# A change to a kernel

A Trainium2 kernel in Tile for eight cores. Each change is traced through the code before it is run; then its result is given, and at the end why.

## The inputs

From the reference program:

~~~python
D_MODEL = 1024
BATCH = 1
SEQ = 1024
DEPTH = 1
CTX_LEN = 256
GRID_W = 64
HG_DK = 128
HG_DV = 128
HG_HEADS = (D_MODEL // 2) // HG_DV
ML_DK = 128
ML_DV = 128
ML_HEADS = (D_MODEL // 2) // ML_DV
HG_KW = HG_HEADS * HG_DK
HG_VW = HG_HEADS * HG_DV
ML_KW = ML_HEADS * ML_DK
ML_VW = ML_HEADS * ML_DV
MIX_WIDTH = HG_VW + ML_VW
HG_CHUNK = 32
ML_CHUNK = 64
CONV_K = 3
N_EXPERTS = 16
EC_CAPACITY = 2
EXPERT_FF = 1024
NORM_EPS = 1e-6
HG_Q = 0
HG_I = HG_Q + HG_KW
HG_G = HG_I + HG_VW
HG_FF = HG_G + HG_VW
ML_Q = HG_FF + 2 * HG_KW
ML_V = ML_Q + 2 * ML_KW
ML_O = ML_V + ML_VW
ML_GATES = ML_O + ML_VW
PROJ_OUT = ML_GATES + 4 * ML_HEADS
kernel_name = "hgrn2_mlstm_ec_moe_diffusion_block"
_drawn_inputs = setup_float32
def setup_float32(seed: int = 0) -> dict:
    key = jax.random.key(0)
    ks = jax.random.split(key, 24)
    f32 = jnp.float32
    nrm = lambda k, shape, s: s * jax.random.normal(k, shape, f32)
    D = D_MODEL
    gate_base = jnp.stack([jnp.zeros((ML_HEADS,), f32), jnp.linspace(3.0, 6.0, ML_HEADS, dtype=f32)])
    ml_gate_b = (jnp.broadcast_to(gate_base, (DEPTH, 2, 2, ML_HEADS)) + nrm(ks[10], (DEPTH, 2, 2, ML_HEADS), 0.1)).reshape(DEPTH, 4 * ML_HEADS)
    return {
        "x": nrm(ks[0], (BATCH, SEQ, D), 1.0),
        "c": nrm(ks[1], (BATCH, D), 1.0),
        "ctx": nrm(ks[2], (BATCH, CTX_LEN, D), 1.0),
        "c_ctx": nrm(ks[3], (D,), 1.0),
        "ada_w": nrm(ks[4], (DEPTH, D, 6 * D), 0.5 * D ** -0.5),
        "ada_b": nrm(ks[5], (DEPTH, 6 * D), 0.02),
        "norm1_w": 1.0 + nrm(ks[6], (DEPTH, D), 0.02),
        "w_in": nrm(ks[7], (DEPTH, D, PROJ_OUT), D ** -0.5),
        "conv_w": nrm(ks[8], (DEPTH, CONV_K, CONV_K, 2 * ML_KW), 1.0 / CONV_K),
        "conv_b": nrm(ks[9], (DEPTH, 2 * ML_KW), 0.02),
        "hg_lb_logits": nrm(ks[11], (DEPTH + 1, 2, HG_KW), 0.5),
        "ml_gate_b": ml_gate_b,
        "hg_norm_w": 1.0 + nrm(ks[12], (DEPTH, HG_VW), 0.02),
        "ml_norm_w": 1.0 + nrm(ks[13], (DEPTH, ML_VW), 0.02),
        "w_out": nrm(ks[14], (DEPTH, MIX_WIDTH, D), MIX_WIDTH ** -0.5),
        "norm2_w": 1.0 + nrm(ks[15], (DEPTH, D), 0.02),
        "router_w": nrm(ks[16], (DEPTH, D, N_EXPERTS), D ** -0.5),
        "exp_w_gate": nrm(ks[17], (DEPTH, N_EXPERTS, D, EXPERT_FF), D ** -0.5),
        "exp_w_up": nrm(ks[18], (DEPTH, N_EXPERTS, D, EXPERT_FF), D ** -0.5),
        "exp_w_down": nrm(ks[19], (DEPTH, N_EXPERTS, EXPERT_FF, D), EXPERT_FF ** -0.5),
        "final_norm_w": 1.0 + nrm(ks[20], (D,), 0.02),
    }
def setup_float32(seed=0):
    import zlib
    import numpy as np
    out = dict(_drawn_inputs(seed))
    spreads = {}
    factors = {'ctx': 4.72,
     'c_ctx': 4.098,
     'ada_b': 3.038,
     'norm1_w': 8.0,
     'conv_b': 64.0,
     'hg_lb_logits': 8.0,
     'hg_norm_w': 8.0,
     'ml_norm_w': 64.0,
     'norm2_w': 8.0,
     'final_norm_w': 8.555,
     'conv_w': 3.255}
    for name, (base, spread) in spreads.items():
        noise = np.random.default_rng([zlib.crc32(name.encode()), seed]).standard_normal(out[name].shape)
        drawn = base * np.exp(spread * noise) if base else spread * noise
        out[name] = __import__('jax').numpy.asarray(drawn.astype(out[name].dtype))
    for name, factor in factors.items():
        out[name] = (out[name] * factor).astype(out[name].dtype)
    return out
def setup_inputs():
    return {k: jnp.asarray(v).astype(jnp.bfloat16) for k, v in setup_float32(0).items()}
~~~

## The kernel

This version passes the check below. Parts that the changes do not touch are left out, as marked.

~~~python
import math
import concourse.bass as bass
from concourse import mybir
from concourse.kernels.custom_comms.mesh import (
    tile_mesh_allgather_device,
    tile_mesh_alltoall_device,
)
from concourse.libnrt import PhysicalAddress
from concourse.replica_groups import get_dma_mask_from_physical, logical_to_physical_core_id
G = [list(range(8))]
AF = mybir.ActivationFunctionType
ALU = mybir.AluOpType
BF = mybir.dt.bfloat16
F32 = mybir.dt.float32
I32 = mybir.dt.int32
U16 = mybir.dt.uint16
HF = mybir.dt.float16
AX = mybir.AxisListType
LN_S = math.log(128.0 ** -0.5 * 0.25)
EPS = 1e-6
def input_shard_spec():
    e = (None, ("core_a", "core_b", "hbm"), None, None)
    return {"exp_w_gate": e, "exp_w_up": e, "exp_w_down": e}
def kernel(tc, ins, outs):
    nc = tc.nc
    V, S, T, P, Y = nc.vector, nc.scalar, nc.tensor, nc.gpsimd, nc.sync
    pid = nc.partition_id()
# ... lines 28 to 36 left out
    ):
        def ps(name, shape=(128, 512), dt=F32):
            return psp.tile(list(shape), dt, name=name, tag="ps")
        def psl(name, shape=(128, 512), dt=F32):
            return plp.tile(list(shape), dt, name=name, tag="pl")
        def ld(out, in_):
            tc.keep_in_program_order(Y.dma_start(out=out, in_=in_))
        def pin(i_):
            tc.keep_in_program_order(i_)
        class Traced:
            def __init__(self, engine):
                self.engine = engine
            def __getattr__(self, name):
                return lambda *a_, **k_: pin(getattr(self.engine, name)(*a_, **k_))
# ... lines 51 to 54 left out
        ifr = cst.tile([128, 128], F32, name="ifr")
        jfr = cst.tile([128, 128], F32, name="jfr")
        iint = s1.tile([128, 128], I32, name="iint")
        jint = s1.tile([128, 128], I32, name="jint")
# ... lines 59 to 62 left out
        idf = cst.tile([128, 128], F32, name="idf")
        pin(V.tensor_tensor(out=idf[:], in0=ifr[:], in1=jfr[:], op=ALU.is_equal))
        ij = cst.tile([128, 2, 128], BF, name="ij")
# ... lines 66 to 68 left out
        idhc = cst.tile([128, 128], HF, name="idhc")
        idh = idhc[:]
        tmpc = s1.tile([128, 128], F32, name="tmpc")
        pin(V.tensor_tensor(out=tmpc[:], in0=ifr[:], in1=jfr[:], op=ALU.add))
        pin(V.tensor_scalar(out=revb, in0=tmpc[:], scalar1=127.0, scalar2=None, op0=ALU.is_equal))
        perm = s1.tile([128, 128], BF, name="perm")
        pin(V.tensor_copy(perm[:], ij[:, bass.ds(dirn, 1), :].rearrange("p o n -> p (o n)")))
        onesb = s1.tile([128, 512], BF, name="onesb")
        pin(V.memset(onesb[:], 1.0))
        neg = cst.tile([128, 8], F32, name="neg")
        pin(V.memset(neg[:], -0.5))
        vT = cst.tile([128, 128], F32, name="vT")
        m1g = cst.tile([128, 8, 6], F32, name="m1g")
        scb = cst.tile([128, 8, 2], HF, name="scb")
        def condition():
            vps = ps("vps", (128, 16), BF)
            T.transpose(vps[:], rowsA[:], idb[0:16, 0:16])
            cth = cst.tile([128, 16], F32, name="cth")
            pin(S.activation(cth[:], vps[:], AF.Tanh, scale=0.5))
            pin(V.scalar_tensor_tensor(out=cth[:], in0=cth[:], scalar=1.0, in1=vps[:], op0=ALU.add, op1=ALU.mult))
            pin(V.tensor_scalar(out=scb[:], in0=cth[:].rearrange("p (v k) -> p k v", v=2), scalar1=0.5, scalar2=None, op0=ALU.mult))
        def start_modulation():
            m1p = ps("m1p", (128, 4))
            for blk in range(2):
                for k in range(8):
                    T.matmul(m1p[:, 2 * blk:2 * blk + 2], lhsT=ada1[:, k, blk * 128:blk * 128 + 128], rhs=scb[:, k, :],
                             start=(k == 0), stop=(k == 7))
            pin(V.tensor_copy(m1s[:, 0:4], m1p[:]))
            tile_mesh_allgather_device(tc, m1g[:], m1s[:], "R p f -> S p R f", replica_groups=G)
        rowsA = cst.tile([16, 128], BF, name="rowsA")
        rowsB = cst.tile([58, 128], BF, name="rowsB")
        rowsC = cst.tile([36, 128], BF, name="rowsC")
        ld(out=rowsA[0:8, :], in_=ins["c"][0, :].rearrange("(r p) -> r p", p=128))
        ld(out=rowsA[8:16, :], in_=ins["c_ctx"][:].rearrange("(r p) -> r p", p=128))
        ada1 = s1.tile([128, 8, 256], BF, name="ada1")
# ... lines 104 to 107 left out
        xs = sx.tile([128, 10, 1024], BF, name="xs", offset=0)
        def load_block(s):
            if s < 2:
                blk = dirn * (1 - 2 * s) + s
                src = ins["ctx"][0, bass.ds(blk * 128, 128), :]
            else:
                c = s - 2
                blk = dirn * (7 - 2 * c) + c
                src = ins["x"][0, bass.ds(blk * 128, 128), :]
            ld(out=xs[:, s, :], in_=src)
        kT = sa.tile([128, 9, 128], HF, name="kT")
        sb = sa.tile([128, 8, 128], BF, name="sb")
        pm = sa.tile([128, 10, 128], HF, name="pm")
# ... lines 121 to 131 left out
        m1s = cst.tile([128, 6], F32, name="m1s")
        gate1 = cst.tile([128, 6], F32, name="gate1")
        ss = s1.tile([128, 2, 2], F32, name="ss")
# ... lines 135 to 141 left out
        pin(V.tensor_tensor(out=ss[:, 0, :], in0=ss[:, 0, :], in1=ss[:, 1, :], op=ALU.add))
        pin(V.tensor_scalar(out=ss[:, 0, :], in0=ss[:, 0, :], scalar1=1.0 / 1024, scalar2=EPS, op0=ALU.mult, op1=ALU.add))
        P.tensor_tensor(out=m1s[:, 4:6], in0=ss[:, 0, :], in1=neg[:, 0:2], op=ALU.pow)
# ... lines 145 to 148 left out
        wt = sa.tile([128, 8, 912], BF, name="wt")
        win = ins["w_in"][0].rearrange("(k p) n -> p k n", p=128)
        CQ, CF, CMQ, CMK, CI, CMV, CG, CGO = 0, 128, 256, 384, 512, 640, 768, 784
# ... lines 152 to 157 left out
        ada2 = sa.tile([128, 8, 512], BF, name="ada2")
# ... lines 159 to 169 left out
        gbias = s1.tile([128, 16], BF, name="gbias")
        ld(out=gbias[:], in_=ins["ml_gate_b"][0, :].partition_broadcast(128))
        m2s = cst.tile([128, 4], F32, name="m2s")
# ... lines 173 to 176 left out
        acol = cst.tile([128, 2, 8], F32, name="acol")
        bcol = cst.tile([128, 2, 8], F32, name="bcol")
# ... lines 179 to 194 left out
        u = sa.tile([128, 8, 1280], HF, name="u")
# ... lines 196 to 212 left out
        tri = s1.tile([128, 128], F32, name="tri")
        V.tensor_tensor(out=tri[:], in0=ifr[:], in1=jfr[:], op=ALU.is_ge)
        onesf = cst.tile([128, 128], F32, name="onesf")
        V.memset(onesf[:], 1.0)
        bigm = s1.tile([128, 128], BF, name="bigm")
        pin(P.tensor_scalar(out=bigm[:], in0=tri[:], scalar1=-1e30, scalar2=1e30, op0=ALU.mult, op1=ALU.add))
        xint = s1.tile([128, 128], I32, name="xint")
        V.tensor_tensor(out=xint[:], in0=iint[:], in1=jint[:], op=ALU.bitwise_xor)
        xm = s1.tile([128, 128], F32, name="xm")
        pin(P.tensor_copy(xm[:], xint[:]))
        P.tensor_tensor(out=xm[:], in0=xm[:], in1=tri[:], op=ALU.mult)
        masks = {}
        mk_ = s1.tile([128, 128], U16, name="mask0")
# ... lines 226 to 228 left out
        for b in (1, 2, 4, 8, 16):
            ge[b] = s1.tile([128, 128], U16, name=f"mask_ge{b}")
# ... lines 231 to 235 left out
        onesw = cst.tile([128, 2, 128], BF, name="onesw")
        V.memset(onesw[:, 0, :], 1.0)
        V.memset(onesw[:, 1, :], 0.5)
        sel3 = cst.tile([96, 16], BF, name="sel3")
        for i in range(3):
            V.tensor_copy(sel3[32 * i:32 * i + 32, :], idb[32 * i:32 * i + 32, 32 * i:32 * i + 16])
        rkc = cst.tile([128, 8], BF, name="rkc")
# ... lines 243 to 245 left out
        order_pe = [True]
        def mm(out, lhsT, rhs, start=True, stop=True):
            i_ = T.matmul(out, lhsT=lhsT, rhs=rhs, start=start, stop=stop)
            if order_pe[0]:
                pin(i_)
        def tr(out, in_, ident):
            i_ = T.transpose(out, in_, ident)
            if order_pe[0]:
                pin(i_)
        def warm(n):
            wp = ps("warm")
            for _ in range(n):
                mm(wp[:], lhsT=onesw[:, 0, :], rhs=g2b[:, 0:512])
        def proj(col, t0, t1, name):
            p_ = ps(name)
            for k in range(8):
                mm(p_[:, 0:t1 - t0], lhsT=wt[:, k, col:col + 128], rhs=u[:, k, t0:t1], start=(k == 0), stop=(k == 7))
            return p_
        lbc = cst.tile([128, 4], F32, name="lbc")
        V.tensor_tensor(out=lbc[:, 0:1], in0=vT[:, 56:57], in1=vT[:, 57:58], op=ALU.subtract)
        S.activation(lbc[:, 1:2], lbc[:, 0:1], AF.Tanh, scale=0.5)
        c2 = cst.tile([128, 4], F32, name="c2")
        V.tensor_scalar(out=c2[:, 0:1], in0=lbc[:, 1:2], scalar1=-0.25, scalar2=0.25, op0=ALU.mult, op1=ALU.add)
        V.tensor_scalar(out=c2[:, 1:2], in0=c2[:, 0:1], scalar1=-1.0, scalar2=None, op0=ALU.mult)
        V.tensor_scalar(out=c2[:, 2:3], in0=c2[:, 0:1], scalar1=-1.0, scalar2=1.0, op0=ALU.mult, op1=ALU.add)
        V.tensor_scalar(out=c2[:, 3:4], in0=c2[:, 0:1], scalar1=0.5, scalar2=None, op0=ALU.mult)
        ff = s1.tile([128, 1280], F32, name="ff")
        kt = s1.tile([128, 1280], HF, name="kt")
        for (t0, t1) in ((0, 256), (256, 768), (768, 1280)):
            zp = proj(CF, t0, t1, "zp")
            tf = scr.tile([128, 512], F32, name="tf", tag="scr")[:, 0:t1 - t0]
# ... lines 277 to 279 left out
        q2 = s1.tile([128, 1024], HF, name="q2")
        qt = s1.tile([128, 1024], HF, name="qt")
        for hf in range(2):
# ... lines 283 to 285 left out
            tq = scr.tile([128, 512], F32, name="tq", tag="scr")
# ... lines 287 to 289 left out
        ssb = s1.tile([128, 8, 128], BF, name="ssb")
        V.memset(ssb[:], 0.0)
        tots = {1: ff}
        for b in (1, 2, 4, 8, 16, 32, 64):
            tots[2 * b] = s1.tile([128, 1280 // (2 * b)], F32, name=f"tot{2 * b}")
        def evac_scores(sp, hf, b):
            V.copy_predicated(ssb[:, 4 * hf:4 * hf + 4, :], masks[b][:].unsqueeze(1).to_broadcast([128, 4, 128]),
                              sp[:].rearrange("p (c n) -> p c n", c=4))
# ... lines 298 to 343 left out
        m2g = cst.tile([128, 8, 4], F32, name="m2g")
        fnw = cst.tile([128, 128], BF, name="fnw")
        rw = cst.tile([128, 8, 16], BF, name="rw")
        wo = wts.tile([128, 8, 1024], BF, name="wo", offset=32768)
        xo = wtb.tile([128, 1024], BF, name="xo")
        wg = wts.tile([128, 2, 8, 1024], BF, name="wg", offset=0)
        wu0 = wtb.tile([128, 8, 1024], BF, name="wu0")
# ... lines 351 to 356 left out
        gate2 = cst.tile([128, 4], F32, name="gate2")
# ... lines 358 to 366 left out
        cws = s1.tile([128, 20], F32, name="cws")
        cwt = s1.tile([128, 2, 2, 9], F32, name="cwt")
        cd = sx.tile([128, 20, 128], BF, name="cd", offset=0)
        pads = [sx.tile([128, 18, 66], HF, name=f"pad{a}", offset=5120 + a * 2400) for a in range(2)]
        cpad = sx.tile([128, 258], HF, name="cpad", offset=9920)
        hv = s1.tile([128, 10, 128], HF, name="hv")
        mv = s1.tile([128, 10, 129], HF, name="mv")
        V.memset(mv[:, :, 128:129], 1.0)
        gts = s1.tile([128, 10, 16], F32, name="gts")
        sndA = s1.tile([128, 8, 128], BF, name="sndA")
        sndB = s1.tile([128, 8, 256], BF, name="sndB")
        def slot_of(c):
            return dirn * (7 - 2 * c) + c
        def token_major(s):
            n = 272 if s < 2 else 400
            vp = ps("vp")
            for k in range(8):
                mm(vp[:, 0:n], lhsT=u[:, k, s * 128:s * 128 + 128], rhs=wt[:, k, CI:CI + n], start=(k == 0), stop=(k == 7))
            S.activation(hv[:, s, :], vp[:, 0:128], AF.Copy)
            S.activation(mv[:, s, 0:128], vp[:, 128:256], AF.Copy)
            S.activation(gts[:, s, :], vp[:, 256:272], AF.Copy)
            if s >= 2:
                S.activation(sndB[:, bass.ds(slot_of(s - 2), 1), 128:256].rearrange("p o n -> p (o n)"), vp[:, 272:400], AF.Copy)
        def conv_proj(a, hf):
            kp = ps("kp")
            for k in range(8):
                mm(kp[:], lhsT=wt[:, k, (CMQ, CMK)[a]:(CMQ, CMK)[a] + 128], rhs=u[:, k, 256 + 512 * hf:768 + 512 * hf],
                   start=(k == 0), stop=(k == 7))
                if k == 3:
                    yield
            S.activation(pads[a][:, 1 + 8 * hf:9 + 8 * hf, 1:65], kp[:].rearrange("p (r c) -> p r c", c=64), AF.Copy)
            yield
# ... lines 399 to 421 left out
        gi = s1.tile([128, 10], F32, name="gi")
        gf = s1.tile([128, 10], F32, name="gf")
        gcl = dirn * 8 + head
        V.tensor_tensor(out=gts[:], in0=gts[:], in1=gbias[:].unsqueeze(1).to_broadcast([128, 10, 16]), op=ALU.add)
        V.tensor_copy(gi[:], gts[:, :, bass.ds(gcl, 1)].rearrange("p s o -> p (s o)"))
        V.tensor_copy(gf[:], gts[:, :, bass.ds(gcl + 4, 1)].rearrange("p s o -> p (s o)"))
        ga = s1.tile([128, 10], F32, name="ga")
# ... lines 429 to 431 left out
        lf = s1.tile([128, 10], F32, name="lf")
        V.scalar_tensor_tensor(out=lf[:], in0=gf[:], scalar=0.0, in1=ga[:], op0=ALU.min, op1=ALU.subtract)
        ce = s1.tile([128, 11], F32, name="ce")
        V.memset(ce[:, 0:1], 0.0)
        V.tensor_tensor_scan(out=ce[:, 1:11], data0=onesf[:, 0:10], data1=lf[:], initial=0.0, op0=ALU.mult, op1=ALU.add)
        bcum = s1.tile([128, 10], F32, name="bcum")
        gg = s1.tile([128, 10], F32, name="gg")
        gsc = s1.tile([128, 10], F32, name="gsc")
        gT = s1.tile([10, 128], F32, name="gT")
        lm = s1.tile([10, 128], F32, name="lm")
        cr = s1.tile([1, 11], F32, name="cr")
        crs = s1.tile([1, 10], F32, name="crs")
        cc = s1.tile([10, 1], F32, name="cc")
        mend = s1.tile([128, 11], F32, name="mend")
        mrow = s1.tile([10, 128], F32, name="mrow")
# ... lines 447 to 449 left out
        em = s1.tile([128, 10], F32, name="em")
        ems = s1.tile([128, 8], F32, name="ems")
        PAIRS = (0, 7, 1, 6, 2, 5, 3, 4)
        wk = s1.tile([128, 10], F32, name="wk")
        ws = s1.tile([128, 10], F32, name="ws")
        wi = s1.tile([10, 128], BF, name="wi")
# ... lines 456 to 510 left out
        cfs = [s1.tile([128, 129], F32, name=f"cf{i}") for i in range(4)]
        sfs = [t_[:, 0:128] for t_ in cfs]
        rB = wtb.tile([128, 8, 256], BF, name="rB")
# ... lines 514 to 549 left out
        mq = s1.tile([128, 1024], HF, name="mq")
        mk = s1.tile([128, 1280], HF, name="mk")
        mqk = [mq, mk]
        tc_ = sx.tile([128, 256], F32, name="tcv", offset=10496)
        tcs = [sx.tile([128, 512], F32, name=f"tcx{i}", offset=11520 + 2048 * i) for i in range(2)]
        def ctx_proj():
            kp = proj(CMK, 0, 256, "kp")
            S.activation(cpad[:, 1:257], kp[:, 0:256], AF.Copy)
        def ctx_conv():
            yc = ps("yc")
            for j in range(3):
                mm(yc[:, 0:256], lhsT=cd[:, 9 + 3 + j, :], rhs=cpad[:, j:j + 256], start=(j == 0), stop=False)
            mm(yc[:, 0:256], lhsT=cd[:, 19, :], rhs=onesb[:, 0:256], start=False, stop=True)
            S.activation(tc_[:, 0:256], yc[:, 0:256], AF.Tanh, scale=0.5)
            V.scalar_tensor_tensor(out=mk[:, 0:256], in0=tc_[:, 0:256], scalar=1.0, in1=yc[:, 0:256], op0=ALU.add, op1=ALU.mult)
        def taps(a, hf):
            part = (q2 if a else kt)[:, 512 * hf:512 * hf + 512]
            pv = part.rearrange("p (r c) -> p r c", c=64)
            for t in range(4):
                i, j = t // 3, t % 3
                src = pads[a][:, 8 * hf + i:8 * hf + i + 8, j:j + 64]
                if t == 0:
                    V.tensor_scalar(out=pv, in0=src, scalar1=cws[:, 9 * a:9 * a + 1], scalar2=cws[:, 18 + a:19 + a], op0=ALU.mult, op1=ALU.add)
                else:
                    V.scalar_tensor_tensor(out=pv, in0=src, scalar=cws[:, 9 * a + t:9 * a + t + 1], in1=pv, op0=ALU.mult, op1=ALU.add)
            return part
# ... lines 576 to 592 left out
        mkT = sx.tile([128, 9, 128], BF, name="mkT", offset=15616)
        cb = sx.tile([128, 8, 129], BF, name="cb", offset=17920)
# ... lines 595 to 653 left out
        mod2 = cst.tile([128, 32], F32, name="mod2")
        V.tensor_tensor(out=mod2[:], in0=m2g[:].rearrange("p r f -> p (r f)"), in1=vT[:, 24:56], op=ALU.add)
        a2c = cst.tile([128, 8], F32, name="a2c")
        V.scalar_tensor_tensor(out=a2c[:], in0=mod2[:, 16:24], scalar=1.0, in1=vT[:, 58:66], op0=ALU.add, op1=ALU.mult)
        b2c = mod2[:, 8:16]
        modb = cst.tile([128, 32], BF, name="modb")
        V.tensor_copy(modb[:], mod2[:])
        g1b = s1.tile([128, 1024], BF, name="g1b")
        g2b = wtb.tile([128, 1024], BF, name="g2b")
# ... lines 663 to 669 left out
        nw = cst.tile([128, 8], F32, name="nw")
        V.tensor_scalar(out=nw[:, 0:4], in0=vT[:, 66:70], scalar1=0.5 * math.sqrt(128.0), scalar2=None, op0=ALU.mult)
        V.tensor_scalar(out=nw[:, 4:8], in0=vT[:, 70:74], scalar1=0.5, scalar2=None, op0=ALU.mult)
# ... lines 673 to 676 left out
        wrs = s1.tile([128, 16], HF, name="wrs")
        wrg = cst.tile([128, 8, 16], HF, name="wrg")
        P.tensor_copy(wrow, wo[:, bass.ds(pid, 1), :].rearrange("p o n -> p (o n)"))
        def fold(engine, ks):
            for k in ks:
                yield engine.tensor_tensor(out=woh[:, k, :], in0=wo[:, k, :], in1=g1b[:], op=ALU.mult)
        for _ in fold(P, range(3)):
            pass
        rwa = cst.tile([128, 8, 16], HF, name="rwa")
# ... lines 686 to 690 left out
        rwg = cst.tile([128, 8, 16], HF, name="rwg")
        V.tensor_tensor(out=rwg[:], in0=rwa[:], in1=mod2[:, 0:8].unsqueeze(2).to_broadcast([128, 8, 16]), op=ALU.mult)
        rbias = cst.tile([128, 16], F32, name="rbias")
# ... lines 694 to 718 left out
        V, S = Traced(V), Traced(S)
# ... lines 720 to 724 left out
        sth = s1.tile([128, 4], F32, name="sth")
        xps = [psl(f"xp{hf}") for hf in range(2)]
        nums, dens = [], []
        def decays(hf):
            wbp = ps("wbp")
            for c in range(4 * hf, 4 * hf + 4):
                mm(wbp[:, (c % 4) * 128:(c % 4) * 128 + 128], lhsT=idb[0:10, c + 2:c + 3].to_broadcast([10, 128]), rhs=wi[:])
            return wbp
        def weigh(hf, wbp):
            V.tensor_tensor(out=wq[:, 512 * hf:512 * hf + 512], in0=mq[:, 512 * hf:512 * hf + 512], in1=wbp[:], op=ALU.mult)
        def scores(hf):
            scp = ps("scp")
            for c in range(4 * hf, 4 * hf + 4):
                s = c + 2
                mm(scp[:, (c % 4) * 128:(c % 4) * 128 + 128], lhsT=mk[:, s * 128:s * 128 + 128], rhs=mq[:, c * 128:c * 128 + 128])
            return scp
        def mask(hf, scp):
            V.tensor_tensor(out=pt[:, 512 * hf:512 * hf + 512], in0=pex[:, 512 * hf:512 * hf + 512], in1=scp[:], op=ALU.mult)
        wbp0 = decays(0)
# ... lines 744 to 764 left out
        S.activation(gA4, g_in, AF.Tanh, scale=0.5)
        S.activation(wrs[:], wrp[:, 0:16], AF.Copy)
        tile_mesh_allgather_device(tc, wrg[:], wrs[:], "R p f -> S p R f", replica_groups=G)
        next(m_)
        weigh(1, wbp1)
        next(m_)
        spare = scores(1)
        mask(1, spare)
        for hf in range(2):
            nump = ps("nump")
            nums.append(nump)
        denp = ps("denp")
        for c in (0, 1, 2, 3, 7, 6, 5, 4):
# ... lines 778 to 780 left out
            lq = wq[:, c * 128:c * 128 + 128]
            mm(nump[:, o0:o0 + 128], lhsT=lt, rhs=mv[:, c + 2, 0:128], start=True, stop=False)
            mm(nump[:, o0:o0 + 128], lhsT=lq, rhs=cb[:, c, 0:128], start=False, stop=True)
            mm(denp[:, at:at + 1], lhsT=lt, rhs=mv[:, c + 2, 128:129], start=True, stop=False)
            mm(denp[:, at:at + 1], lhsT=lq, rhs=cb[:, c, 128:129], start=False, stop=True)
        V, S = freeV, freeS
        rden = s1.tile([128, 8], F32, name="rden")
        def inverse():
            pin(S.activation(rden[:], denp[:, 0:8], AF.Abs))
            pin(V.tensor_tensor(out=rden[:], in0=rden[:], in1=ems[:], op=ALU.max))
            pin(V.reciprocal(rden[:], rden[:]))
        def heads_out(hf):
            for i_ in range(4):
                at = 4 * hf + (i_ // 2) * 2
                pick = dirn if i_ % 2 == 0 else 1 - dirn
                dst = sndA[:, PAIRS[4 * hf + i_], :]
                src = nums[hf][:].rearrange("p (c n) -> p c n", c=4)[:, (i_ // 2) * 2:(i_ // 2) * 2 + 2, :][:, bass.ds(pick, 1), :].rearrange("p o n -> p (o n)")
                by = rden[:, at:at + 2][:, bass.ds(pick, 1)]
                if hf == 0:
                    pin(S.activation(dst, src, AF.Copy, scale=by))
                else:
                    pin(V.tensor_scalar(out=dst, in0=src, scalar1=by, scalar2=None, op0=ALU.mult))
        for h in range(4):
            pin(S.activation(ff[:, 512 + h * 128:640 + h * 128], h3[:, h, :], AF.Square, accum_out=sth[:, h:h + 1]))
        P.tensor_scalar(out=sth[:], in0=sth[:], scalar1=128 * EPS, scalar2=None, op0=ALU.add)
        P.tensor_tensor(out=sth[:], in0=sth[:], in1=neg[:, 0:4], op=ALU.pow)
        pin(V.scalar_tensor_tensor(out=gA4, in0=gA4, scalar=1.0, in1=g_in, op0=ALU.add, op1=ALU.mult))
# ... lines 808 to 814 left out
        for k in range(8):
            tr(xop[:, k * 128:k * 128 + 128], xo[:, k * 128:k * 128 + 128], idb)
        mm(wrp[:].rearrange("p (h n) -> p h n", h=4), lhsT=revb, rhs=rB[:, 1::2, 128:256], start=True, stop=True)
        for _ in range(3):
            mm(denp[:], lhsT=onesw[:, 0, :], rhs=g2b[:, 0:512])
        pin(S.activation(gB, wrp[:], AF.Tanh, scale=0.5))
        epsl = cst.tile([128, 2], F32, name="epsl")
        P.memset(epsl[:, 0:1], EPS)
        pin(S.activation(epsl[:, 1:2], epsl[:, 0:1], AF.Sqrt))
        pin(V.tensor_copy(xoT, xop))
        pin(V.tensor_scalar(out=gB, in0=gB, scalar1=1.0, scalar2=None, op0=ALU.add))
# ... lines 826 to 828 left out
        for k in range(4):
            pin(S.activation(q2[:, 512 + k * 128:640 + k * 128], mhp[:, k * 128:k * 128 + 128], AF.Copy, scale=nw[:, k:k + 1]))
        warm(1)
        rA = wtb.tile([128, 8, 128], BF, name="rA")
        tile_mesh_alltoall_device(tc, rA[:], sndA[:], replica_groups=G)
        esx.__exit__(None, None, None)
        esa.__exit__(None, None, None)
        esc.__exit__(None, None, None)
        est.__exit__(None, None, None)
        with tc.tile_pool(name="dp", bufs=1, space=bass.MemoryType.DRAM) as dpool, tc.sbuf_pool(name="s2", bufs=1, reuse_waits="tile") as s2, tc.sbuf_pool(name="so", bufs=1, reuse_waits="tile") as so:
            wd = s2.tile([128, 2, 8, 1024], BF, name="wd")
            wu1 = s2.tile([128, 8, 1024], BF, name="wu1")
# ... lines 841 to 843 left out
            st = s2.tile([128, 16], F32, name="st")
            iob = s2.tile([128, 128], HF, name="iob")
            P.tensor_copy(iob[:], ifr[:])
            bst = s2.tile([128, 4, 6], F32, name="bst")
            jk = s2.tile([128, 512], F32, name="jk")
            mlp = ps("mlp")
            m3 = mlp[:].rearrange("p (h n) -> p h n", h=4)
            mm(m3, lhsT=idb, rhs=rA[:, 0::2, :], start=True, stop=False)
            mm(m3, lhsT=revb, rhs=rA[:, 1::2, :], start=False, stop=True)
            mv4 = st[:, 0:8].rearrange("p (h t) -> p h t", t=2)
            for h in range(4):
# ... lines 855 to 857 left out
            pin(S.activation(st[:, 8:12], mv4[:, :, 1], AF.Sqrt, bias=epsl[:, 0:1]))
            pin(V.reciprocal(st[:, 8:12], st[:, 8:12]))
            xc = so.tile([128, 4, 128], F32, name="xc", offset=0)
            mix = so.tile([128, 512], HF, name="mix", offset=2048)
# ... lines 862 to 864 left out
            for h in range(4):
                if h % 2 == 0:
                    V.tensor_scalar(out=mix[:, h * 128:h * 128 + 128], in0=xc[:, h, :], scalar1=st[:, 8 + h:9 + h], scalar2=None, op0=ALU.mult)
                else:
                    S.activation(mix[:, h * 128:h * 128 + 128], xc[:, h, :], AF.Copy, scale=st[:, 8 + h:9 + h])
            for hf in range(2):
                for k in range(4):
# ... lines 872 to 882 left out
            mixT = so.tile([128, 4, 128], HF, name="mixT", offset=3072)
            for k in range(4):
                if k % 2 == 0:
                    V.tensor_scalar(out=mixT[:, k, :], in0=mxp[k], scalar1=nw[:, 4 + k:5 + k], scalar2=None, op0=ALU.mult)
                else:
                    S.activation(mixT[:, k, :], mxp[k], AF.Copy, scale=nw[:, 4 + k:5 + k])
            x1 = s2.tile([128, 1024], HF, name="x1")
            rsx = s2.tile([128, 4], F32, name="rsx")
# ... lines 891 to 897 left out
            pin(V.tensor_copy(x1[:, 0:512], xps[0][:]))
            pin(V.scalar_tensor_tensor(out=jk[:], in0=x1[:, 0:512], scalar=1.0, in1=x1[:, 0:512], op0=ALU.mult, op1=ALU.mult, accum_out=rsx[:, 0:1]))
            jk1 = so.tile([128, 512], F32, name="jk1", offset=10240)
            pin(S.activation(jk1[:], xps[1][:], AF.Square, accum_out=rsx[:, 1:2]))
            pin(V.tensor_copy(x1[:, 512:1024], xps[1][:]))
            pin(S.activation(epsl[:, 1:2], epsl[:, 0:1], AF.Exp))
            pay = s2.tile([128, 16], F32, name="pay")
# ... lines 905 to 907 left out
            lg = s2.tile([128, 16], F32, name="lg")
            mx = s2.tile([128, 2], F32, name="mx")
            V.scalar_tensor_tensor(out=lg[:], in0=lgp[:], scalar=rsx[:, 3:4], in1=rbias[:], op0=ALU.mult, op1=ALU.subtract)
            V.tensor_reduce(out=mx[:, 0:1], in_=lg[:], axis=AX.X, op=ALU.min)
            S.activation(lg[:], lg[:], AF.Exp, scale=-1.0, bias=mx[:, 0:1], accum_out=mx[:, 1:2])
            V.reciprocal(mx[:, 1:2], mx[:, 1:2])
            V.tensor_scalar(out=pay[:, 0:16], in0=lg[:], scalar1=mx[:, 1:2], scalar2=None, op0=ALU.mult)
            x1n = s2.tile([128, 1024], HF, name="x1n")
            pin(V.tensor_scalar(out=x1n[:], in0=x1[:], scalar1=rsx[:, 3:4], scalar2=32.0, op0=ALU.mult, op1=ALU.mult))
            payg = s2.tile([128, 8, 16], F32, name="payg")
            x1g = wts.tile([128, 8, 1024], HF, name="x1g", offset=32768)
            x1r = s2.tile([128, 8, 128], HF, name="x1r")
            with tc.collective(replica_groups=G, shared_outs=[payg[:], x1g[:], x1r[:]], sems=3) as cc:
                cc.remote_dma_broadcast_einops(payg[:], pay[:], remote_sem=cc.sems[0], repeat="R p f -> S p R f")
                cc.remote_dma_broadcast_einops(x1g[:], x1n[:], remote_sem=cc.sems[1], repeat="R p f -> S p R f")
                cc.remote_dma_broadcast_einops(x1r[:], x1[:].rearrange("p (r n) -> p r n", r=8), remote_sem=cc.sems[2],
                                               rearrange="R P S F -> S P R F")
                cc.wait_inc(cc.sems[0], 16, acquire=[payg[:]])
                cc.wait_inc(cc.sems[1], 16, acquire=[x1g[:]])
                cc.wait_inc(cc.sems[2], 16, acquire=[x1r[:]])
            gate3 = s2.tile([128, 1], F32, name="gate3")
            ld(out=gate3[:], in_=payg[:, 0, 0:1])
            def load_down(e, halves=(0, 1)):
                for hf in halves:
                    ld(out=wd[:, e, 4 * hf:4 * hf + 4, :],
                       in_=ins["exp_w_down"][0, e, 512 * hf:512 * hf + 512, :].rearrange("(k p) n -> p k n", p=128))
            load_down(0)
            x1d = dpool.tile([1024, 1024], HF, name="x1d")
            ld(out=x1d[:, :].rearrange("(r p) n -> p r n", p=128), in_=x1g[:])
            load_down(1, (0,))
            af = s2.tile([128, 2, 8], F32, name="af")
            key3 = s2.tile([128, 3, 32], F32, name="key3")
            P.memset(key3[:, :, 16:32], 0.0)
            halves = key3[:].rearrange("p i c -> p (i c)").bitcast(BF)[:, 1::2]
            kidx = s2.tile([128, 8], I32, name="kidx")
            P.iota(kidx[:], [[-128, 8]], base=1023, channel_multiplier=-1)
            V.scalar_tensor_tensor(out=key3[:].bitcast(I32)[:, 0, 0:16].rearrange("p (e r) -> p e r", e=2), in0=payg[:].bitcast(I32)[:, :, bass.ds(pid * 2, 2)].rearrange("p r e -> p e r"), scalar=-1024,
                                   in1=kidx[:].unsqueeze(1).to_broadcast([128, 2, 8]), op0=ALU.bitwise_and, op1=ALU.bitwise_or)
            keyf = key3[:, 0, 0:16].rearrange("p (e r) -> p e r", e=2)
            tid = s2.tile([128, 8], I32, name="tid")
            P.iota(tid[:], [[128, 8]], base=0, channel_multiplier=1)
            P.tensor_copy(af[:].rearrange("p e r -> p r e"), payg[:, :, bass.ds(pid * 2, 2)])
            afr = s2.tile([128, 2, 8, 2], HF, name="afr")
            P.tensor_copy(afr[:, 0, :, 1], tid[:])
# ... lines 952 to 957 left out
            kT3 = s2.tile([96, 128], BF, name="kT3")
            V.tensor_copy(kT3[:], ktp3[:])
            arow = so.tile([128, 2, 1024], F32, name="arow", offset=4096)
            cmps = [so.tile([128, 1024], BF, name=f"cmp{i}", offset=12288 + 2048 * i) for i in range(8)]
            zb = s2.tile([128, 128], BF, name="zb")
            V.memset(zb[:], 0.0)
            ohs = s2.tile([128, 2, 1024], BF, name="ohs")
            xsT = s2.tile([128, 8, 256], HF, name="xsT")
            gcol = s2.tile([128, 2], F32, name="gcol")
            yr = [s2.tile([128, 8, 128], BF, name=f"yr{e}") for e in range(2)]
            def spread_keys(e):
                for hf in range(2):
                    ap_ = ps("arp")
                    for r in range(4):
                        c_ = 8 * e + 4 * hf + r
                        mm(ap_[:, r * 128:r * 128 + 128], lhsT=sel3[:, c_:c_ + 1].to_broadcast([96, 128]), rhs=kT3[:])
                    if hf == 0:
                        pin(V.tensor_copy(arow[:, e, 0:512], ap_[:]))
                    else:
                        pin(S.activation(arow[:, e, 512:1024], ap_[:], AF.Copy))
            rank = s2.tile([128, 2, 8], F32, name="rank")
            oht = s2.tile([128, 2, 8, 128], HF, name="oht")
            def compare(rows):
                for r in rows:
                    kc = keyf[:, 0, r:r + 1]
                    if r >= 5:
                        pin(S.activation(cmps[r][:], arow[:, 0, :], AF.Sign, scale=-1.0, bias=kc))
                    elif r == 4:
                        P.tensor_scalar(out=cmps[r][:], in0=arow[:, 0, :], scalar1=kc, scalar2=None, op0=ALU.is_lt)
                    else:
                        pin(V.tensor_scalar(out=cmps[r][:], in0=arow[:, 0, :], scalar1=kc, scalar2=None, op0=ALU.is_lt))
            def one_hot(e):
                for r in range(8):
                    pin(V.tensor_scalar(out=oht[:, e, r, :], in0=iob[:], scalar1=rank[:, e, r:r + 1], scalar2=None, op0=ALU.is_equal))
            def count():
                rkp = ps("rkp", (128, 8))
                mm(rkp[:], lhsT=onesw[:, 0, :], rhs=rkc[:], start=True, stop=False)
                for r in (0, 5, 1, 2, 6, 3, 4, 7):
                    for b in range(8):
                        mm(rkp[:, b:b + 1], lhsT=cmps[r][:, b * 128:b * 128 + 128], rhs=onesw[:, 1 if r >= 5 else 0, 0:1],
                           start=False, stop=(r == 7 and b == 7))
                    if r in (0, 5, 1, 2):
                        warm(1)
                pin(V.tensor_copy(rank[:, 0, :], rkp[:]))
                one_hot(0)
            def row_ranks():
                nkey = s2.tile([128, 8], F32, name="nkey")
                pin(V.tensor_scalar(out=nkey[:], in0=keyf[:, 1, :], scalar1=-1.0, scalar2=None, op0=ALU.mult))
                for r in range(8):
                    if r >= 4:
                        pin(S.activation(cmps[r][:], arow[:, 1, :], AF.Sign, bias=nkey[:, r:r + 1], accum_out=rank[:, 1, r:r + 1]))
                    else:
                        pin(V.tensor_scalar(out=cmps[r][:], in0=arow[:, 1, :], scalar1=keyf[:, 1, r:r + 1], scalar2=0.0, op0=ALU.is_gt,
                                            op1=ALU.add, accum_out=rank[:, 1, r:r + 1]))
                pin(V.tensor_scalar(out=rank[:, 1, 4:8], in0=rank[:, 1, 4:8], scalar1=0.5, scalar2=511.5, op0=ALU.mult, op1=ALU.add))
                one_hot(1)
            def slot_major(e):
                hp = psl("hp", (128, 1024), HF)
                for r in range(8):
                    tr(hp[:, r * 128:r * 128 + 128], oht[:, e, r, :], idh)
                return hp
            def share_slots(e, hp):
                pin(S.activation(ohs[:, e, :], hp[:], AF.Copy))
                send(ohas[e][:], ohs[:, e, :], repeat="R p f -> S p R f")
            def gates_of(e):
                gp = ps("gp", (128, 2))
                for r in range(8):
                    mm(gp[:], lhsT=oht[:, e, r, :], rhs=afr[:, e, r, :], start=(r == 0), stop=(r == 7))
                return gp
            def modulate(e, banks):
                for k in range(8):
                    dst = xsT[:, k, e * 128:e * 128 + 128]
                    n = 8 // len(banks)
                    src = banks[k // n][:, (k % n) * 128:(k % n) * 128 + 128]
                    if k // n % 2 == 1:
                        pin(V.tensor_scalar(out=dst, in0=src, scalar1=a2c[:, k:k + 1], scalar2=b2c[:, k:k + 1], op0=ALU.mult, op1=ALU.add))
                    else:
                        pin(S.activation(dst, src, AF.Identity, scale=a2c[:, k:k + 1], bias=b2c[:, k:k + 1]))
            def dispatch():
                dps = [ps("dp", (128, 256)) for _ in range(4)]
                for dp in dps[0:2]:
                    mm(dp[:], lhsT=zb[:], rhs=g2b[:, 0:256], start=True, stop=False)
                def spread(k, r):
                    mm(dps[k // 2][:, (k % 2) * 128:(k % 2) * 128 + 128], lhsT=x1g[:, r, k * 128:k * 128 + 128], rhs=oht[:, 0, r, :],
                       start=(k >= 4 and r == 0), stop=(r == 7 and (k >= 4 or k % 2 == 1)))
# ... lines 1043 to 1051 left out
            def fetch():
                gp = gates_of(1)
                row = s2.tile([128, 1], I32, name="row")
                pin(V.tensor_copy(row[:], gp[:, 1:2]))
                pin(V.tensor_scalar(out=gcol[:, 1:2], in0=gp[:, 0:1], scalar1=1.0 / 1024, scalar2=None, op0=ALU.mult))
                P.indirect_dma_start(xrow[:], None, x1d[:, :], bass.IndirectOffsetOnAxis(ap=row[:, 0:1], axis=0))
                gate4 = s2.tile([128, 1], HF, name="gate4")
                ld(out=gate4[:], in_=xrow[:, 0:1])
                load_down(1, (1,))
            def fetched():
                banks = [ps("xrp", (128, 512), HF) for _ in range(2)]
                for k in range(8):
                    tr(banks[k // 4][:, (k % 4) * 128:(k % 4) * 128 + 128], xrow[:, k * 128:k * 128 + 128], idh)
                modulate(1, banks)
            xrow = s2.tile([128, 1024], HF, name="xrow")
            hTs = [s2.tile([128, 8, 128], BF, name=f"hT{e}") for e in range(2)]
            def gate_up(e, hf):
                gp_ = ps("gp_")
                up_ = ps("up_")
                for (acc, wsrc) in ((gp_, wg[:, e]), (up_, (wu0, wu1)[e])):
                    for f in range(4):
                        for k in range(8):
                            mm(acc[:, f * 128:f * 128 + 128], lhsT=wsrc[:, k, (4 * hf + f) * 128:(4 * hf + f) * 128 + 128],
                               rhs=xsT[:, k, e * 128:e * 128 + 128], start=(k == 0), stop=(k == 7))
                    if acc is gp_:
                        yield
                yield
                th = s2.tile([128, 512], F32, name=f"th{hf}")
                pin(S.activation(th[:], gp_[:], AF.Tanh, scale=0.5))
                pin(V.scalar_tensor_tensor(out=th[:], in0=th[:], scalar=1.0, in1=gp_[:], op0=ALU.add, op1=ALU.mult))
                pin(V.scalar_tensor_tensor(out=hTs[e][:, 4 * hf:4 * hf + 4, :].rearrange("p f n -> p (f n)"), in0=th[:], scalar=0.5,
                                           in1=up_[:], op0=ALU.mult, op1=ALU.mult))
                yield
            def down(e, between=None):
                got = None
                ysb = s2.tile([128, 8, 128], BF, name=f"ysb{e}")
                for hf in range(2):
                    yp_ = ps("yp_")
                    for k in range(8):
                        mm(yp_[:], lhsT=hTs[e][:, k, :], rhs=wd[:, e, k, 512 * hf:512 * hf + 512], start=(k == 0), stop=(k == 7))
                    if between and hf == 0:
                        got = between()
                    pin(V.scalar_tensor_tensor(out=ysb[:, 4 * hf:4 * hf + 4, :].rearrange("p f n -> p (f n)"), in0=yp_[:],
                                               scalar=gcol[:, e:e + 1], in1=g2b[:, 512 * hf:512 * hf + 512], op0=ALU.mult, op1=ALU.mult))
                send(yr[e][:], ysb[:], rearrange="R P S F -> S P R F")
                return got
            zps = []
            def zslice(b):
                return zps[b // 2][:, (b % 2) * 128:(b % 2) * 128 + 128]
            def combine(e, q):
                if e == 0:
                    zps.append(psl(f"zp{q}") if q < 2 else ps(f"zp{q}"))
                    mm(zps[q][:, 0:256].rearrange("p (b n) -> p b n", b=2), lhsT=idb, rhs=x1r[:, 2 * q:2 * q + 2, :],
                       start=True, stop=False)
                for b in (2 * q, 2 * q + 1):
                    for r in range(8):
                        mm(zslice(b), lhsT=ohas[e][:, r, b * 128:b * 128 + 128], rhs=yr[e][:, r, :], start=False,
                           stop=(e == 1 and r == 7 and b % 2 == 1))
            ohas = [so.tile([128, 8, 1024], BF, name=f"oha{e}", offset=16384 * e) for e in range(2)]
# ... lines 1111 to 1126 left out
            def middle():
                fetched()
                share_slots(0, hp0)
            with tc.collective(replica_groups=G, shared_outs=[ohas[0][:], ohas[1][:], yr[0][:], yr[1][:]], sems=4) as cc:
                sent = []
                def send(out, in_, **how):
                    cc.remote_dma_broadcast_einops(out, in_, remote_sem=cc.sems[len(sent)], **how)
                    sent.append(out)
                down(0, middle)
                zg = wu0[:].rearrange("p k n -> p (k n)").bitcast(F32).rearrange("p (h r n) -> p h r n", h=4, r=8)
                sqg = s2.tile([128, 4, 8, 2], F32, name="sqg")
                P.memset(sqg[:], 0.0)
                zw = s2.tile([128, 4, 128], F32, name="zw")
                zwb = zw[:].bitcast(BF)
                sqs = s2.tile([128, 4, 2], F32, name="sqs")
                pin(V.tensor_scalar(out=fnw[:], in0=fnw[:], scalar1=32.0, scalar2=None, op0=ALU.mult))
                for hf in range(2):
                    for _ in gate_up(1, hf):
# ... lines 1145 to 1147 left out
                down(1)
                for sem, out in zip(cc.sems, sent):
                    cc.wait_inc(sem, 16, acquire=[out])
            combine(0, 0)
            epsc = s2.tile([128, 2], F32, name="epsc")
            pin(V.memset(epsc[:], 1024 * EPS))
            pin(S.activation(epsc[:, 1:2], epsc[:, 0:1], AF.Sqrt))
            combine(0, 1)
            combine(0, 2)
            combine(0, 3)
            ot = wts.tile([128, 8, 1024], BF, name="ot", offset=18432)
            rf = s2.tile([128, 8], F32, name="rf")
            zgb = zg.bitcast(BF)
            def roots(q):
                rfh = rf[:, 2 * q:2 * q + 2]
                pin(V.tensor_reduce(out=rfh, in_=sqg[:, q, :, :].rearrange("p r b -> p b r"), axis=AX.X, op=ALU.add))
                pin(S.activation(rfh, rfh, AF.Sqrt, bias=epsc[:, 0:1]))
            def scale(b, eng):
                o4 = ot[:, b, :].rearrange("p (r n) -> p r n", r=8)
                src = zgb[:, b // 2, :, 128 * (b % 2):128 * (b % 2) + 128]
                if eng is S:
                    pin(S.activation(o4, src, AF.Copy, scale=rf[:, b:b + 1]))
                else:
                    pin(V.tensor_scalar(out=o4, in0=src, scalar1=rf[:, b:b + 1], scalar2=None, op0=ALU.mult))
            def columns(q):
                combine(1, q)
                pin(V.tensor_tensor(out=zwb[:, q, :].rearrange("p (b n) -> p b n", b=2),
                                    in0=zps[q][:, 0:256].rearrange("p (b n) -> p b n", b=2),
                                    in1=fnw[:].unsqueeze(1).to_broadcast([128, 2, 128]), op=ALU.mult))
                for b in range(2):
                    pin(S.activation(jk[:, 0:128], zslice(2 * q + b), AF.Square, accum_out=sqs[:, q, b:b + 1]))
            with tc.collective(replica_groups=G, shared_outs=[wu0[:], sqg[:]], sems=8) as cc:
                def to_rank0(steps):
                    for arm in tc.SwitchCoreId([mybir.EngineType.Pool], n=128):
                        r = arm.logical % 8
                        dst = logical_to_physical_core_id(arm.logical - r, 0)
                        pa = PhysicalAddress.from_phys(dst, node_id=0)
                        mask = get_dma_mask_from_physical(int(arm), dst)
                        n = sum(bin(get_dma_mask_from_physical(logical_to_physical_core_id(arm.logical - r + i, 0), dst)).count("1")
                                for i in range(8))
                        for (send, q) in steps:
                            if send:
                                cc.remote_dma(zg[:, q, r, :], zw[:, q, :], remote_sem=cc.sems[q], pid=pa.pnc, routing_id=pa.rid,
                                              dma_engine_mask=mask)
                                cc.remote_dma(sqg[:, q, r, :], sqs[:, q, :], remote_sem=cc.sems[4 + q], pid=pa.pnc, routing_id=pa.rid,
                                              dma_engine_mask=mask)
                            elif r == 0:
                                cc.wait_inc(cc.sems[q], n, acquire=[zg[:, q]])
                                cc.wait_inc(cc.sems[4 + q], n, acquire=[sqg[:, q]])
                columns(0)
                to_rank0([(True, 0), (False, 0)])
                columns(1)
                to_rank0([(True, 1)])
                roots(0)
                columns(2)
                to_rank0([(True, 2), (False, 1)])
                pin(V.reciprocal(rf[:, 0:2], rf[:, 0:2]))
                scale(0, V)
                columns(3)
                scale(1, V)
                to_rank0([(True, 3), (False, 2)])
                to_rank0([(False, 3)])
                for q in range(1, 4):
                    roots(q)
                    pin(V.reciprocal(rf[:, 2 * q:2 * q + 2], rf[:, 2 * q:2 * q + 2]))
                    scale(2 * q, V)
                    scale(2 * q + 1, V)
            with tc.If(store_pid == 0):
                for b in range(8):
                    Y.dma_start(out=outs[0][0, 128 * b:128 * b + 128, :], in_=ot[:, b, :])
~~~

## The check

Each version is built for the chip and then run in the instruction-level simulator with its race detector on. The run must end, and the outputs must be finite and agree with the reference within bounds. A version can fail by a data race, a semaphore race, a deadlock, NaN or inf, wrong values, a read of memory that it has not written, or a refusal by the build. The simulator fills memory that was never written with NaN and refuses most reads of bytes that still belong to an earlier tile. Tile gives a tile its slot at its first write; tiles of one tag take their slots in the order in which the code first writes them, while other ready work may be reordered; a deadlock over slots is found when the kernel is built.

## Change 1, to the kernel above

~~~diff
--- before.py
+++ after.py
@@ -1133,12 +1133,8 @@
                     cc.remote_dma_broadcast_einops(out, in_, remote_sem=cc.sems[len(sent)], **how)
                     sent.append(out)
                 down(0, middle)
-                zg = wu0[:].rearrange("p k n -> p (k n)").bitcast(F32).rearrange("p (h r n) -> p h r n", h=4, r=8)
-                sqg = s2.tile([128, 4, 8, 2], F32, name="sqg")
-                P.memset(sqg[:], 0.0)
-                zw = s2.tile([128, 4, 128], F32, name="zw")
+                zw = s2.tile([128, 4, 130], F32, name="zw")
                 zwb = zw[:].bitcast(BF)
-                sqs = s2.tile([128, 4, 2], F32, name="sqs")
                 pin(V.tensor_scalar(out=fnw[:], in0=fnw[:], scalar1=32.0, scalar2=None, op0=ALU.mult))
                 for hf in range(2):
                     for _ in gate_up(1, hf):
@@ -1157,10 +1153,12 @@
             combine(0, 3)
             ot = wts.tile([128, 8, 1024], BF, name="ot", offset=18432)
             rf = s2.tile([128, 8], F32, name="rf")
-            zgb = zg.bitcast(BF)
+            zg = wts.tile([128, 4, 8, 130], F32, name="zg", offset=0)
+            P.memset(zg[:, :, :, 128:130], 0.0)
+            zgb = zg[:].bitcast(BF)
             def roots(q):
                 rfh = rf[:, 2 * q:2 * q + 2]
-                pin(V.tensor_reduce(out=rfh, in_=sqg[:, q, :, :].rearrange("p r b -> p b r"), axis=AX.X, op=ALU.add))
+                pin(V.tensor_reduce(out=rfh, in_=zg[:, q, :, 128:130].rearrange("p r b -> p b r"), axis=AX.X, op=ALU.add))
                 pin(S.activation(rfh, rfh, AF.Sqrt, bias=epsc[:, 0:1]))
             def scale(b, eng):
                 o4 = ot[:, b, :].rearrange("p (r n) -> p r n", r=8)
@@ -1171,12 +1169,12 @@
                     pin(V.tensor_scalar(out=o4, in0=src, scalar1=rf[:, b:b + 1], scalar2=None, op0=ALU.mult))
             def columns(q):
                 combine(1, q)
-                pin(V.tensor_tensor(out=zwb[:, q, :].rearrange("p (b n) -> p b n", b=2),
+                pin(V.tensor_tensor(out=zwb[:, q, 0:256].rearrange("p (b n) -> p b n", b=2),
                                     in0=zps[q][:, 0:256].rearrange("p (b n) -> p b n", b=2),
                                     in1=fnw[:].unsqueeze(1).to_broadcast([128, 2, 128]), op=ALU.mult))
                 for b in range(2):
-                    pin(S.activation(jk[:, 0:128], zslice(2 * q + b), AF.Square, accum_out=sqs[:, q, b:b + 1]))
-            with tc.collective(replica_groups=G, shared_outs=[wu0[:], sqg[:]], sems=8) as cc:
+                    pin(S.activation(jk[:, 0:128], zslice(2 * q + b), AF.Square, accum_out=zw[:, q, 128 + b:129 + b]))
+            with tc.collective(replica_groups=G, shared_outs=[zg[:]], sems=4) as cc:
                 def to_rank0(steps):
                     for arm in tc.SwitchCoreId([mybir.EngineType.Pool], n=128):
                         r = arm.logical % 8
@@ -1189,11 +1187,8 @@
                             if send:
                                 cc.remote_dma(zg[:, q, r, :], zw[:, q, :], remote_sem=cc.sems[q], pid=pa.pnc, routing_id=pa.rid,
                                               dma_engine_mask=mask)
-                                cc.remote_dma(sqg[:, q, r, :], sqs[:, q, :], remote_sem=cc.sems[4 + q], pid=pa.pnc, routing_id=pa.rid,
-                                              dma_engine_mask=mask)
                             elif r == 0:
                                 cc.wait_inc(cc.sems[q], n, acquire=[zg[:, q]])
-                                cc.wait_inc(cc.sems[4 + q], n, acquire=[sqg[:, q]])
                 columns(0)
                 to_rank0([(True, 0), (False, 0)])
                 columns(1)
~~~

### Trace

1. The hunks in order.
   - Hunk 1: `zg` as a view of `wu0`, `sqg` with its memset, and `sqs` go; `zw` grows from [128, 4, 128] to [128, 4, 130] F32.
   - Hunk 2: `zg` becomes its own tile, `wts.tile([128, 4, 8, 130], F32, name="zg", offset=0)`. `P.memset(zg[:, :, :, 128:130], 0.0)` is added, `zgb` is its BF view, and `roots` reads columns 128:130 of `zg`.
   - Hunk 3: the product goes to `zwb[:, q, 0:256]` and the square sums to `zw[:, q, 128 + b:129 + b]`. The collective shares `zg[:]` with `sems=4`.
   - Hunk 4: the `sqg` DMAs and the waits on `cc.sems[4 + q]` go.

2. Does `zw` keep its indices straight? A row is 130 F32, or 260 BF. BF columns 0:256 are F32 columns 0:128, and the square sums sit at F32 columns 128 and 129, which are BF 256 to 259. For q = 0 the product covers bytes 0 to 511 of the row and the sums bytes 512 to 519; q = 3 starts at byte 1560 and ends at 2079 of 2080. The accumulator outputs remain F32 in SBUF. Every byte of `zw[:, q, :]` is written by `columns(q)` before its send, so the source is complete.

3. Do the bytes of `zg` collide with a neighbour? 4 * 8 * 130 * 4 = 16640 bytes, at 0 to 16639 of `wts`. `ot` runs from 18432 to 34815, so those two are apart. `wg` holds 2 * 8 * 1024 * 2 = 32768 bytes from offset 0 and lies under `zg`. `x1g` begins at 32768 and does not touch it. The pool's extent does not grow, since `x1g` ends at 49152.

4. Is `wg` still being read when `zg` takes its bytes? The last readers are the matmuls of `gate_up(1, hf)`, written before `down(1)`, and the memset of `zg` is written afterwards. As the first write of a tile over `wg`, it must wait for those matmuls. No `wg` reader follows, so there is no cycle over the slot. The matmuls themselves depend on nothing later than the memset.

5. Can a peer's data arrive before rank 0 is ready? The memset on rank 0 touches columns 128:130, which the incoming `zg[:, q, r, :]` also writes. `shared_outs=[zg[:]]` names the whole tile, and the memset is written ahead of that collective. Entry to the collective is where peers learn that the shared output may be written, so the memset comes first by data dependence on `zg`.

6. Do the counts agree? Each sender makes one DMA per q on `cc.sems[q]`. Rank 0 waits for `n`, the sum of mask bit counts over eight senders for one DMA each. For q = 0, 1, 2 and 3 a distinct semaphore is used, indices 0 to 3, and `sems=4` covers them. The removed waits guarded only `sqg`; the square sums now travel in the same DMA as the products, so `acquire=[zg[:, q]]` covers both parts.

7. Are the new operands legal? The memset is GPSIMD into SBUF. `roots` has VectorE read an SBUF view with an 8-long and a 2-long free axis, reduced along r. The partition step stays in dim 0 throughout. `zg` starts at byte 0 of its pool and `r` steps 520 bytes, a multiple of 4, so starts are element-aligned, as the Trainium skill's SBUF page asks.

8. Who writes the bytes that `scale` reads, on each rank? `scale(b, V)` reads `zgb[:, b // 2, :, 128 * (b % 2):128 * (b % 2) + 128]`. For b = 0 that is F32 columns 0:64 of all eight r of q = 0; for b = 1 columns 64:128; for b = 7 columns 64:128 of q = 3. On rank 0 all of these arrive from eight senders: `dst = logical_to_physical_core_id(arm.logical - r, 0)`, and r = 0..7 fill `zg[:, q, r, :]`. The wait is taken under `elif r == 0`.

9. And on ranks 1 to 7? The printed calls `scale(0, V)`, `scale(1, V)` and those in the `for q in range(1, 4)` loop stand outside any `tc.If` and outside `SwitchCoreId`. Only the final output DMA is under `tc.If(store_pid == 0)`. So rank 3, for example, runs `scale(0, V)` too. Its own `zg` receives nothing from peers, because every destination is the group's rank 0. Its local writes to `zg` are the memset of columns 128:130 alone, 8 of every 520 bytes.

10. Was this so before the change? Previously the view was of `wu0`, whose expert weights are loaded on every rank. Ranks 1 to 7 therefore scaled finite weights belonging to that same tile, with `sqg` zeroed in full for `roots`. The view supplied an owner and contents for each byte. The new tile supplies them for `roots` through the memset, yet leaves columns 0:128 without a writer under the name `zg`.

11. What do those bytes hold on rank 3? They are bytes of `wg`: the row (q = 0, r = 0) covers bytes 0 to 519 of the pool, last written as gate weights of expert 0. They still belong to the earlier tile `wg`. The check refuses most reads of that kind, even though the numbers would be finite and `ot` on that rank is never stored. No printed line writes `zg[:, :, :, 0:128]` on ranks 1 to 7, and `acquire` on rank 0 brings nothing to them.

12. Weighing. The space, counts, ordering and indices of steps 2 to 7 close. Step 9 is met on every schedule: the first `scale(0, V)` on a rank other than 0 reads bytes of `wg` under the name `zg`. The remaining uncertainty is whether the collective's `shared_outs` makes the whole of `zg` count as written on cores that receive nothing; the Trainium skill does not say. The forecast is a refused read of another tile's data in `scale`.

Verdict before the run: it reads memory that it has not written, or goes out of bounds (chance of passing: 34 in 100).

### Result

The version read memory that it had not written, or went out of bounds.

~~~text
concourse.bass_interp.WorkerFailure: Worker process crashed during simulation: 2 (exit code 1), 3 (exit code 1), 4 (exit code 1), 6 (exit code 1), 7 (exit code 1)
Worker 2 raised RuntimeError: Attempt to read data for sbuf tensor zg_2342 (id: 199) accessed memory that's potentially conflicting with
- wg_529 (line 349, id: 77)
(The other workers' errors are in this exception's `raised`, and on stderr.)
~~~

## Trying a fix

Step 11 found this fault: on worker 2, `scale` reads columns 0:128 of `zg_2342`, which still belong to `wg_529`. Every rank needs a write of those columns before the collective. Widening the memset supplies it, and keeps the single tile and DMA.

~~~diff
--- before.py
+++ after.py
@@ -1155,5 +1155,5 @@
             rf = s2.tile([128, 8], F32, name="rf")
             zg = wts.tile([128, 4, 8, 130], F32, name="zg", offset=0)
-            P.memset(zg[:, :, :, 128:130], 0.0)
+            P.memset(zg[:], 0.0)
             zgb = zg[:].bitcast(BF)
             def roots(q):
~~~

The memset now owns all 16640 bytes of `zg` on every rank, so ranks 1 to 7 scale finite zeros by finite roots. It precedes the collective that shares `zg[:]`, so peers' writes should follow it. Counts and space do not change. The remaining risk is a second fault behind the first, in the 520-byte sends or in the tile's ordering over `wg`; neither shows a defect in the printed lines. Chance of passing: 88 in 100.

The patched version was refused by the build.

~~~text
(TensorTensor: I-423)Source Kernel "test_kernel:timed_kernel"File "kernel.py",line 235 [ERROR] [NCC_EBIR039] Integer operation subtract with dtype uint16 not supported on Pool engine - This operation/dtype combination is not supported on Pool engine. Bitwise ops (and, or, xor, not) are only supported on DVE for 32-bit integers. abs_value_int is a unary op and not valid for TensorTensor.
~~~

### A second try, on top of the first

The run shows no read of `wg` bytes. The build reports another refusal that the simulator's error could have hidden, so the first try is neither confirmed nor refuted. The message says that a uint16 `subtract` at line 235 is not supported on Pool. That line is left out, just before `onesw`. Its operands are likely the U16 `ge` masks, and its engine name likely `P`, as in the nearby printed lines. The widened memset is F32 and far later, and no hunk of the change touches these masks, so nothing printed shows the change setting it off. A repair can put the subtraction on VectorE, keeping the U16 dtype that `copy_predicated` uses. Only printed lines may be edited, so `P` names VectorE over the block and is restored before `onesw`.

~~~diff
--- before.py
+++ after.py
@@ -227,4 +227,5 @@
         masks[0] = mk_
         ge = {}
+        P = V
         for b in (1, 2, 4, 8, 16):
             ge[b] = s1.tile([128, 128], U16, name=f"mask_ge{b}")
@@ -234,4 +235,5 @@
             masks[b] = ge[b]
             P.tensor_tensor(out=ge[b][:], in0=ge[b][:], in1=ge[2 * b][:], op=ALU.subtract)
+        P = nc.gpsimd
         onesw = cst.tile([128, 2, 128], BF, name="onesw")
         V.memset(onesw[:, 0, :], 1.0)
~~~

If line 235 calls through `P`, its subtraction now runs on VectorE with the same 0 and 1 values, exact in its fp32 arithmetic. Program order stays acyclic and Tile orders the mask reads. The main risk is that the left-out line names its engine otherwise, in which case the message returns unchanged. Another unsupported Pool operation may also stand in a later left-out part. The full memset of `zg` stays. Chance of passing: 66 in 100.

The patched version passed the check.

The run confirms that both tries together pass, though the patched version was not run on a chip. The full memset cures the read. The memset alone was refused by the build, and the rebinding of `P` was not tried without it. The kernel above leaves line 235 out, but the context of the second diff prints it as `P.tensor_tensor(out=ge[b][:], in0=ge[b][:], in1=ge[2 * b][:], op=ALU.subtract)`, so the rebinding moves that call to VectorE; it also moves any call through `P` in the lines between, which are not printed. The second try's "that the simulator's error could have hidden" does not fit the check as described, in which the build comes before the simulator. The first try's "Every rank needs a write of those columns before the collective" is false for rank 0: `cc.remote_dma(zg[:, q, r, :], ...)` fills them.

## Why change 1 failed

On ranks 1 to 7 nothing writes columns 0:128 of the new `zg`, yet `scale` reads them there. The check refuses most reads of bytes that still belong to an earlier tile, here `wg`, those of `scale` among them, and `wait_inc` writes none: it executes nothing by default, and the join only pads counts. Before the change `zg` was a view of `wu0`, which `gate_up` reads as weights on every rank, and `sqg` was memset whole.

The second rule is the build's: an integer subtract of uint16 is not supported on Pool. No printed line shows why the build took that line in the kernel before the change and in change 1.

From the printed code only the checker objects to the first fault: the `ot` of ranks 1 to 7 is not stored, though the line defining `store_pid` is left out. A chip was not run.

The trace in hindsight. Steps 9 and 11 decided it. Step 9 holds, and so does step 11 but for its range of bytes 0 to 519, which is wrong: the memset wrote bytes 512 to 519 of each row, so the gate weights remained in 0 to 511. Step 5 rests on a guess, that entry to the collective tells peers when they may write; no printed line shows it. Step 10's "loaded on every rank" rests on left-out load lines, supported by `gate_up` reading `wu0`. The result settles step 12's doubt: `shared_outs` does not make `zg` count as written on a core that receives nothing. The patched version bears out the bytes, counts and indices of steps 2, 3 and 6, for it keeps the 130-column rows and the four semaphores. No step looked at the masks before `onesw`, where the build's refusal arose, and no hunk of the change touches them.

To carry over. When the receive buffer for a send to one core becomes a fresh tile, check on every non-receiving core who writes each byte that its unguarded reads touch.
